# A change to a kernel

A Trainium2 kernel in raw Bass. Each change is traced through the code before it is run; then its result is given, and at the end why.

## The inputs

From the reference program:

~~~python
D_MODEL = 1024
BATCH = 1
SEQ = 256
DEPTH = 1
HEAD_DIM = 64
ROT_DIM = HEAD_DIM // 4
ROPE_THETA = 500000.0
N_HEADS_A = 8
MOBA_BLOCK = 256
MOBA_TOPK = 3
MOBA_CHUNK = 64
DIL_PAIRS = ((128, 1), (512, 4), (2048, 16))
HEADS_PER_GROUP_B = 4
N_HEADS_B = HEADS_PER_GROUP_B * len(DIL_PAIRS)
WIDTH_A = N_HEADS_A * HEAD_DIM
WIDTH_B = N_HEADS_B * HEAD_DIM
WIDTH_B_OUT = HEADS_PER_GROUP_B * HEAD_DIM
IN_COLS = 3 * WIDTH_A + 3 * WIDTH_B + 2 * D_MODEL
N_EXPERTS = 32
TOP_K = 4
D_FF = D_MODEL
SWIGLU_LIMIT = 7.0
SWIGLU_ALPHA = 1.702
EXPERT_BLOCK = 128
NORM_EPS = 1e-5
kernel_name = "moba_dilated_gated_moe_hybrid"
_drawn_inputs = setup_inputs
def setup_inputs(seed: int = 0) -> dict:
    key = jax.random.key(seed)
    ks = jax.random.split(key, 20)
    f32 = jnp.float32
    nrm = lambda k, shape, s: jax.random.normal(k, shape, f32) * s
    L, D, E, F = DEPTH, D_MODEL, N_EXPERTS, D_FF
    return {
        "x": nrm(ks[0], (BATCH, SEQ, D), 1.0),
        "ln_mix_g": 1.0 + nrm(ks[1], (L, D), 0.02),
        "w_in": nrm(ks[2], (L, D, IN_COLS), D ** -0.5),
        "b_gate_a": nrm(ks[3], (L, D), 0.02),
        "b_gate_b": nrm(ks[4], (L, D), 0.02),
        "w_o_a": nrm(ks[5], (L, WIDTH_A, D), WIDTH_A ** -0.5),
        "w_o_b": nrm(ks[6], (L, WIDTH_B_OUT, D), WIDTH_B_OUT ** -0.5),
        "w_out": nrm(ks[7], (L, D, D), D ** -0.5),
        "ln_ffn_g": 1.0 + nrm(ks[8], (L, D), 0.02),
        "w_router": nrm(ks[9], (L, D, E), D ** -0.5),
        "b_router": nrm(ks[10], (L, E), 0.01),
        "w_gate": nrm(ks[11], (L, E, D, F), D ** -0.5),
        "b_gate": nrm(ks[12], (L, E, F), 0.01),
        "w_up": nrm(ks[13], (L, E, D, F), D ** -0.5),
        "b_up": nrm(ks[14], (L, E, F), 0.01),
        "w_down": nrm(ks[15], (L, E, F, D), F ** -0.5),
        "b_down": nrm(ks[16], (L, E, D), 0.01),
        "ln_final_g": 1.0 + nrm(ks[17], (D,), 0.02),
    }
def setup_inputs(seed=0):
    import zlib
    import numpy as np
    out = dict(_drawn_inputs(seed))
    spreads = {}
    factors = {'b_gate_a': 8.0,
     'b_gate_b': 21.472,
     'b_gate': 23.994,
     'b_up': 34.946,
     'b_down': 22.798,
     'ln_final_g': 23.799,
     'ln_mix_g': 2.675,
     'b_router': 3.093}
    for name, (base, spread) in spreads.items():
        noise = np.random.default_rng([zlib.crc32(name.encode()), seed]).standard_normal(out[name].shape)
        drawn = base * np.exp(spread * noise) if base else spread * noise
        out[name] = __import__('jax').numpy.asarray(drawn.astype(out[name].dtype))
    for name, factor in factors.items():
        out[name] = (out[name] * factor).astype(out[name].dtype)
    return out
~~~

## The kernel

This version passes the check below. Parts that the changes do not touch are left out, as marked.

~~~python
from contextlib import ExitStack
import concourse.bass as bass
from concourse import mybir
P = 128
D = 1024
KT = D // P
SEQ = 256
NB = SEQ // P
HD = 64
HEADS_A = 8
HEADS_G = 4
DILATIONS = (1, 4, 16)
# ... lines 13 to 18 left out
SCALE = HD ** -0.5
# ... lines 20 to 27 left out
PARTS = 4
# ... lines 29 to 47 left out
CHUNK = 512
# ... lines 49 to 52 left out
CHUNK_COL = [0, 512, 1024, 1536, 2048, 2560, 3072, 3584, 3840, 4352, 4864, 5376]
QA, KA, QB, KB = 0, 4, 8, 14
C_ID, C_TRI, C_ONE, C_IOTA, C_EID, C_COS, C_SIN, C_PAIR, C_FAR, C_IOTF = 0, 128, 256, 384, 448, 449, 481, 513, 577, 705
N_CONST = 769
# ... lines 57 to 84 left out
        at = MASK_A[b][0]
# ... lines 86 to 89 left out
    return c, m
def layer(nc, x, ln_mix_g, w_in, b_gate_a, b_gate_b, w_o_a, w_o_b, w_out, ln_ffn_g, w_router, b_router,
          w_gate, b_gate, w_up, b_up, w_down, b_down, ln_final_g, consts, masks, out):
    ctx = ExitStack()
    def sb(name, shape, dt=F32):
        return ctx.enter_context(nc.sbuf_tensor(name, shape, dt))
    def sem(name):
# ... lines 97 to 103 stand in the diff
        wd = sb("wd", [P, KT, D])
        ht_at = nc.sbuf_base + (-nc.sbuf_base) % 32
        h_t = sb("h_t", [P, KT, SEQ])
        pool = [nc.alloc_sbuf_tensor_at(f"pool{n}", [P, RUN, D], F32, offset=pool_at + n * RUN * D * 4) for n in range(7)]
        slots = [wu[:, 0:4, :], wu[:, 4:8, :], wd[:, 0:4, :], wd[:, 4:8, :]]
        slots = [s.rearrange("p a f -> p (a f)").rearrange("p (k c) -> p k c", c=CHUNK) for s in slots]
        w_hi = nc.alloc_sbuf_tensor_at("w_hi", [P, 2, KT, CHUNK], F32R, offset=wg_at)
        w_lo = nc.alloc_sbuf_tensor_at("w_lo", [P, 4, KT, CHUNK], F32R, offset=wg_at + KT * D * 4)
        def as_rows(t):
            return t.rearrange("p s k c -> p (s k c)").rearrange("p (k n) -> p k n", n=D)
        wo_raw, wo_hi, wo_lo = wu[:, 2:8, :], as_rows(w_hi[:, 0:2]), as_rows(w_lo[:, 0:2])[:, 2:8, :]
        wx_raw, wx_lo = wd, as_rows(w_lo[:, 2:4])
        xs = sb("xs", [P, NB, D])
        h_lo = nc.alloc_sbuf_tensor_at("h_lo", [P, NB, KT, P], F32R, offset=pool_at)
        h_hi = nc.alloc_sbuf_tensor_at("h_hi", [P, NB, KT, P], F32R, offset=ht_at)
        o_hi, o_lo = [t[:].rearrange("p b k t -> p (b k t)").rearrange("p (k t) -> p k t", t=SEQ) for t in (h_hi, h_lo)]
        attn_at = nc.sbuf_base + (-nc.sbuf_base) % 32
        attn = sb("attn", [P, 20 * SEQ + N_MASK])
        qk_t = attn[:, 0:20 * SEQ].rearrange("p (k t) -> p k t", t=SEQ)
        msk = attn[:, 20 * SEQ:20 * SEQ + N_MASK]
        mix_t = qk_t[:, 0:8, :]
        gates_at = nc.sbuf_base + (-nc.sbuf_base) % 32
        gates = sb("gates", [P, 2, KT, SEQ])
        o_at = nc.sbuf_base + (-nc.sbuf_base) % 32
        o_t = sb("o_t", [P, 6, SEQ])
        work_at = nc.sbuf_base + (-nc.sbuf_base) % 32
        work = sb("work", [P, 4608])
        v_tok = sb("v_tok", [P, NB, 1280])
        slot_wv = nc.alloc_sbuf_tensor_at("slot_wv", [P, RUN, D], F32, offset=work_at + 2560 * 4)
        mix_lo = nc.alloc_sbuf_tensor_at("mix_lo", [P, KT, SEQ], F32R, offset=attn_at)
        mix_ha = nc.alloc_sbuf_tensor_at("mix_ha", [P, 6, SEQ], F32R, offset=o_at)
        mix_hb = nc.alloc_sbuf_tensor_at("mix_hb", [P, 2, SEQ], F32R, offset=attn_at + 24 * SEQ * 4)
        mix_hi = [mix_ha[:, k, :] for k in range(6)] + [mix_hb[:, k, :] for k in range(2)]
# ... lines 137 to 142 stand in the diff
        rot_a = work[:, 1024:1152]
        rot_b = work[:, 1152:1280]
        probs = [work[:, 0:768], work[:, 768:1536]]
        masked = [work[:, 1536:2304], work[:, 2304:3072]]
        p_t = [work[:, 3072:3840], work[:, 3840:4608]]
        cst = sb("cst", [P, N_CONST])
        rows = sb("rows", [24, P])
        rows_at = nc.sbuf_base + (-nc.sbuf_base) % 32
        rows_f = sb("rows_f", [2, RUN * P])
        cols = sb("cols", [P, 32])
        bias_at = nc.sbuf_base + (-nc.sbuf_base) % 32
        bias_raw = sb("bias_raw", [P, 2, 512])
        bias_tab = nc.alloc_sbuf_tensor_at("bias_tab", [P, 2, 512], F32R, offset=bias_at)
        w_rt = sb("w_rt", [P, KT, E])
        b_rt = sb("b_rt", [P, E])
        stat = sb("stat", [P, 64])
        ring = [attn[:, 8 * SEQ:24 * SEQ].rearrange("p (k c) -> p k c", c=D), slot_wv]
# ... lines 160 to 163 left out
        x_rows, g_act, sig = work[:, 1792:2304], v_tok[:, 1, 768:1280], attn[:, 24 * SEQ:26 * SEQ]
# ... lines 165 to 167 left out
        b_dn = [o_t[0:E, 5, :], work[0:E, 2304:2560], w_rt[0:E].rearrange("p k e -> p (k e)"), work[0:E, 384:640]]
        x_g = o_t[:, 3:5, :].rearrange("p a t -> p (a t)").rearrange("p (k c) -> p k c", c=SLOTS)
        a_t = o_t[:, 0:2, :].rearrange("p a t -> p (a t)").rearrange("p (k c) -> p k c", c=SLOTS)
        sel_ts = [o_t[:, 2, :], o_t[:, 5, :]]
        sel = work[:, 0:128].rearrange("p (b c) -> p b c", c=SLOTS)
        pick_bias = nc.alloc_sbuf_tensor_at("pick_bias", [P, 2 * SLOTS], F32R, offset=work_at + 128 * 4)
        bias_hi = nc.alloc_sbuf_tensor_at("bias_hi", [P, 2, 512], F32R, offset=gates_at + 12 * SEQ * 4)
        sel_p = work[:, 1536:1792].rearrange("p (b c) -> p b c", c=2 * SLOTS)
        iota_o = work[:, 256:320]
        pick = [work[:, at:at + 128].rearrange("p (k e) -> p k e", e=E) for at in (384, 512)]
        pick_p = work[:, 640:768].rearrange("p (k e) -> p k e", e=E)
        logits = work[:, 768:832].rearrange("p (b e) -> p b e", e=E)
        chosen = work[:, 832:896].rearrange("p (b e) -> p b e", e=E)
        prob = work[:, 896:960].rearrange("p (b e) -> p b e", e=E)
        pos = work[:, 960:1024].rearrange("p (b e) -> p b e", e=E)
        prob_t = work[0:E, 1024:1280]
        tab = work[0:E, 1280:1344]
        offs = work[:, 1344:1360]
        top_v = work[:, 1400:1416]
        top_f = work[:, 1416:1424]
        top_e = work[:, 1424:1432]
        top_i = sb("top_i", [P, NB, 8], U32)
        over_i = sb("over_i", [1, 20], I32)
        ps = ctx.enter_context(nc.psum_tensor("ps", [P, 8, 512], F32))
        G, U, X, DN, Y = 0, 1, 2, 3, 4
        PROJ = ((0, 1), (4, 5))
# ... lines 194 to 197 left out
        COPIED_BEFORE = (0, 0, 2, 4, 6, 9, 11, 13)
        ident = cst[:, C_ID:C_ID + P]
        tri = cst[:, C_TRI:C_TRI + P]
        ones = cst[:, C_ONE:C_ONE + P]
        iota = cst[:, C_IOTA:C_IOTA + 64]
        tri_far, iota_far = cst[:, C_FAR:C_FAR + P], cst[:, C_IOTF:C_IOTF + 64]
        pairs_id = cst[:, C_PAIR:C_PAIR + 64].rearrange("p (h e) -> p h e", e=E)
# ... lines 205 to 211 stand in the diff
        wx_hi_ready, wx_lo_ready, row_used = sem("wx_hi_ready"), sem("wx_lo_ready"), sem("row_used")
        mix_hi_ready, mix_lo_ready = sem("mix_hi_ready"), sem("mix_lo_ready")
        ld_ring = [sem(f"ld_ring{s}") for s in range(RING)]
        ld_last = [sem(f"ld_last{r}") for r in range(3)]
        ld_part = {n: [sem(f"ld_part{n}_{r}") for r in first_rows(n)[1:]] for n in range(RING, RING + PIECES)}
        parts_used = sem("parts_used")
        halved = {E * PIECES - 3: [sem(f"ld_third_last{r}") for r in range(2)], E * PIECES - 2: [sem(f"ld_second_last{r}") for r in range(2)]}
        o_hi_ready, o_lo_ready = sem("o_hi_ready"), sem("o_lo_ready")
        oproj_done, oproj_a_done, wout_done = sem("oproj_done"), sem("oproj_a_done"), sem("wout_done")
        sq_act, sq_res, sq_fin = sem("sq_act"), sem("sq_res"), sem("sq_fin")
        sq_done, var_ready, rstd_ready, xn_ready = sem("sq_done"), sem("var_ready"), sem("rstd_ready"), sem("xn_ready")
        neg_half = sem("neg_half")
        rows_turned, cols_ready = sem("rows_turned"), sem("cols_ready")
        x_turned, h_ready, h_lo_ready = sem("x_turned"), sem("h_ready"), sem("h_lo_ready")
        hi_ready, lo_ready = sem("hi_ready"), sem("lo_ready")
        proj_done, proj_read = sem("proj_done"), sem("proj_read")
# ... lines 228 to 232 left out
        gate_done, gate_read = sem("gate_done"), sem("gate_read")
        gates_ready = sem("gates_ready")
# ... lines 235 to 258 left out
        win_v = w_in[0].rearrange("(k p) n -> p k n", p=P)
# ... lines 260 to 290 left out
        def _(sp):
            sp.dma_start(xs[:, 0, :], x_v[0]).then_inc(ld_x[0], 16)
            def chunk(c):
                if c >= 4:
                    sp.wait_ge(proj_done, NB * (c - 3))
                n = V_CHUNKS[c][1] if c in V_CHUNKS else CHUNK
                sp.dma_start(slots[c % 4][:, :, 0:n], win_v[:, :, CHUNK_COL[c]:CHUNK_COL[c] + n])\
                  .then_inc(ld_chunk[c % 4], 16)
# ... lines 299 to 310 stand in the diff
            sp.dma_start(rows_f[:], ln_ffn_g[0].rearrange("(j c) -> j c", c=RUN * P)).then_inc(ld_rows, 16)
            chunk(4)
            sp.dma_start(msk, masks).then_inc(ld_msk, 16)
            for part in range(2):
                for h in range(2):
                    at = 2 * E * part + E * h
# ... lines 317 to 338 left out
            sp.wait_ge(oproj_done, KT)
# ... lines 340 to 362 left out
            for q in range(4):
                sp.dma_start(b_dn[q], b_down[0][:, SEQ * q:SEQ * q + SEQ]).then_inc(ld_bdn, 16)
# ... lines 365 to 377 left out
            sp.dma_start(g_fin, ln_final_g.rearrange("(a d) -> a d", a=1).broadcast_to([P, D])).then_inc(ld_gfin, 16)
# ... lines 379 to 392 left out
            sp.wait_ge(stored, 64)
        @block.gpsimd
        def _(pool):
            pool.memset(stat[:, 60:62], -0.5).then_inc(neg_half, 1)
            pool.wait_ge(neg_half, 1)
            for n in range(3 * NB):
# ... lines 399 to 406 stand in the diff
                    i = PARTS * (c - N_CHUNKS) + q
                    act.activation(wo_hi[:, i, :], wo_raw[:, i, :], ACT.Copy).then_inc(hi_ready, 1)
                    return
                n = V_CHUNKS[c][1] if c in V_CHUNKS else CHUNK
                act.activation(w_hi[:, c % 2, 2 * q:2 * q + 2, 0:n], slots[c % 4][:, 2 * q:2 * q + 2, 0:n], ACT.Copy)\
                   .then_inc(hi_ready, 1)
            def chunk_loaded(c):
# ... lines 414 to 448 stand in the diff
                    act.wait_ge(row_max, s + 1)
                    act.activation(probs[u % 2][:, at:at + w], masked[u % 2][:, at:at + w], ACT.Exp,
                                   bias=stat[:, 20 + (s % 4):21 + (s % 4)], scale=SCALE,
                                   accum_out=stat[:, 24 + (s % 4):25 + (s % 4)]).then_inc(exp_done, 1)
            def evac_o(t):
                act.wait_ge(pv_done, tile_end[t] + 1)
                act.activation(o_t[:, t, :], ps[:, PV, SEQ * (t % 2):SEQ * (t % 2) + SEQ], ACT.Copy).then_inc(o_ready, 1)
            def split_biases():
                act.wait_ge(ld_bias, 16 * 8)
                act.activation(bias_hi[2 * E:P], bias_raw[2 * E:P], ACT.Copy).then_inc(bias_hi_ready, 1)
                act.activation(bias_tab[0:2 * E], bias_raw[0:2 * E], ACT.Copy).then_inc(bias_hi_ready, 1)
            def starts_late(u):
                return u % 2 == 0 and u // 2 in LATE
            act.wait_ge(cols_ready, 2)
            tiles_out = 0
            for u in range(N_UNITS):
# ... lines 465 to 468 left out
                for c, q in parts_after(u):
# ... lines 470 to 472 left out
                    split_hi(c, q)
# ... lines 474 to 482 left out
                if u == 8:
                    split_biases()
            def split_o(t0, t1):
                act.wait_ge(o_ready, t1)
                act.activation(o_hi[:, t0:t1, :], o_t[:, t0:t1, :], ACT.Copy).then_inc(o_hi_ready, 1)
            act.wait_ge(gate_done, 16)
# ... lines 489 to 506 stand in the diff
            split_row(4)
            for k in (2, 3):
                act.wait_ge(row_used, k - 1)
                split_row(k)
                if k == 2:
                    split_row(5)
            split_row(6)
            split_row(7)
            def square_residual(b, h):
# ... lines 516 to 519 left out
                act.activation(work[:, 1792:2304], xs[:, b, 512 * h:512 * h + 512], ACT.Square, scale=D ** -0.5,
                               accum_out=stat[:, 44 + n:45 + n]).then_inc(sq_res, 1)
            def turned_residual(b, h):
                act.wait_ge(x_turned, 4 + 2 * b + h + 1)
                act.activation(h_t[:, 4 * h:4 * h + 4, P * b:P * b + P],
                               ps[:, 6 + h, :].rearrange("p (k t) -> p k t", t=P), ACT.Copy).then_inc(ht_act, 1)
# ... lines 526 to 532 left out
            for b in range(NB):
                act.wait_ge(rt_exp_in, b + 1)
                act.activation(top_e[:, 4 * b:4 * b + 4], top_v[:, 8 * b:8 * b + 4], ACT.Exp,
                               bias=stat[:, 30 + b:31 + b], accum_out=stat[:, 32 + b:33 + b]).then_inc(rt_exp, 1)
            def item_sigmoid(n):
                act.wait_ge(g_ready, n + 1)
                act.activation(sig, g_act, ACT.Sigmoid, scale=ALPHA).then_inc(sig_done, 1)
            def turned_selection(count, bank=DN, dst=sel_ts[0]):
                act.wait_ge(sel_turned, count)
                act.activation(dst, ps[:, bank, 0:SEQ], ACT.Copy).then_inc(sel_t_ready, 1)
            def gathered_out(n):
                act.wait_ge(gathered, n + 1)
                act.activation(x_rows, ps[:, X, :], ACT.Copy).then_inc(x_rows_ready, 1)
            def turned_activation(n, dst=a_t):
                act.wait_ge(a_turned, n + 1)
                act.activation(dst.rearrange("p (h j) c -> p j h c", h=2),
                               ps[:, G, :].rearrange("p (j h c) -> p j h c", h=2, c=SLOTS), ACT.Copy)\
                   .then_inc(a_t_ready, 1)
            def item_out(n, used):
                act.wait_ge(pieces_used, used)
                act.activation(y_bufs[0], ps[:, DN, :], ACT.Copy).then_inc(y_ready, 1)
            def expert(n):
                if n == 0:
                    act.wait_ge(prob_turned, 1)
                    act.activation(prob_t, ps[0:E, DN, 0:SEQ], ACT.Copy).then_inc(prob_t_ready, 1)
# ... lines 558 to 565 left out
            def last_pair():
# ... lines 567 to 576 left out
                act.activation(y_bufs[1][0:SLOTS], ps[0:SLOTS, U, :], ACT.Copy).then_inc(y_ready, 1)
# ... lines 578 to 591 left out
            for b in range(NB):
                act.wait_ge(combined, (count + E) * 4 - (2 * NB - 2 - 2 * b))
                act.activation(work[:, D * b:D * b + D], ps[:, Y + 2 * b:Y + 2 * b + 2, :].rearrange("p h c -> p (h c)"), ACT.Square,
                               scale=D ** -0.5, accum_out=stat[:, 50 + b:51 + b]).then_inc(sq_fin, 1)
            act.wait_ge(rstd_ready, 2 * NB + 1)
            act.wait_ge(y_gained, 1)
            act.activation(y_out[:, 0, 0:512], xs[:, 0, 0:512], ACT.Copy, scale=stat[:, 16:17]).then_inc(fin_act, 1)
            act.wait_ge(rstd_ready, 3 * NB)
            act.wait_ge(y_gained, 2)
            act.activation(y_out[:, 1, 512:1024], xs[:, 1, 512:1024], ACT.Copy, scale=stat[:, 17:18]).then_inc(fin_act, 1)
            act.wait_ge(fin_act, 2)
            act.dma_start(out_v[1][:, 512:1024], y_out[:, 1, 512:1024]).then_inc(stored, 16)
        @block.tensor
        def _(pe):
            def turn(out_ap, in_ap):
                n = in_ap.shape[0]
                return pe.transpose(out_ap, in_ap, ident[0:n, 0:n])
            pe.wait_ge(ld_cst, 16)
# ... lines 610 to 619 stand in the diff
                nonlocal qk_turns
                for b in range(NB):
                    pe.wait_ge(rotated, qk_turns + 1)
                    if qk_turns >= 2:
                        pe.wait_ge(qk_ready, qk_turns - 1)
                    for k in range(4):
                        mm = turn(ps[:, 2 + b, P * k:P * k + P], stage[b][:, P * k:P * k + P])
                    mm.then_inc(qk_turned, 1)
                    qk_turns += 1
            def lo_by_hi(c, b, bank, n, last=False):
                pe.wait_ge(h_lo_ready, 2 * (b + 1))
                for k in range(KT):
                    mm = pe.matmul(ps[:, bank, 0:n], h_lo[:, b, k, :], w_hi[:, c % 2, k, 0:n],
                                   start=False, stop=(last and k == KT - 1))
                return mm
            def hi_by_lo(c, b, bank, n, last=False):
                for k in range(KT):
                    if k % 2 == 0:
                        pe.wait_ge(lo_ready, PARTS * c + k // 2 + 1)
# ... lines 639 to 663 stand in the diff
                    turn(ps[:, 7, 0:24], rows[:])
                    for r in range(RUN):
                        mm = turn(ps[:, 7, 24 + 2 * r:26 + 2 * r], every_fourth(rows_f, r))
                    mm.then_inc(rows_turned, 1)
                n = V_CHUNKS[c][1] if c in V_CHUNKS else CHUNK
                for b in range(NB):
                    bank = PROJ[c % 2][b]
                    if c >= 2:
                        pe.wait_ge(proj_read, NB * (c - 2) + b + 1)
                    for k in range(KT):
                        if k % 4 == 0:
                            pe.wait_ge(h_ready, 2 * b + k // 4 + 1)
                        if k % 2 == 0:
                            pe.wait_ge(hi_ready, PARTS * c + k // 2 + 1)
                        pe.matmul(ps[:, bank, 0:n], h_hi[:, b, k, :], w_hi[:, c % 2, k, 0:n], start=(k == 0), stop=False)
                    if b == 0:
                        lo_by_hi(c, b, bank, n)
                        mm = hi_by_lo(c, b, bank, n, last=True)
                    else:
                        hi_by_lo(c, b, bank, n)
                        mm = lo_by_hi(c, b, bank, n, last=True)
                    mm.then_inc(proj_done, 1)
# ... lines 686 to 704 left out
            def scores(q):
                if COPIED_BEFORE[q]:
                    pe.wait_ge(p_ready, COPIED_BEFORE[q])
                elif q == 1:
                    pe.wait_ge(proj_read, NB * 8)
# ... lines 710 to 713 left out
            def gate_tile(t, ks=range(KT)):
                c = GATE_CHUNK0 + t // 4
                if ks[0] == 0:
                    if t % 4 == 0:
                        pe.wait_ge(hi_ready, PARTS * (c + 1))
                        pe.wait_ge(lo_ready, PARTS * (c + 1))
                    if t >= 2:
                        pe.wait_ge(gate_read, t - 1)
                    elif t == 0:
                        pe.wait_ge(proj_read, NB * 7)
                cut = slice(P * (t % 4), P * (t % 4) + P)
                for k in ks:
                    pe.matmul(ps[:, t % 2, 0:SEQ], w_hi[:, c % 2, k, cut], h_hi[:, :, k, :], start=(k == 0), stop=False)
                    pe.matmul(ps[:, t % 2, 0:SEQ], w_hi[:, c % 2, k, cut], h_lo[:, :, k, :], start=False, stop=False)
                    mm = pe.matmul(ps[:, t % 2, 0:SEQ], w_lo[:, c % 4, k, cut], h_hi[:, :, k, :],
                                   start=False, stop=(k == KT - 1))
                if ks[-1] == KT - 1:
# ... lines 731 to 752 left out
            pe.wait_ge(cols_ready, 2)
# ... lines 754 to 777 left out
            def mixer_a(m):
                if m < 2:
                    pe.wait_ge(gate_read, 15 + m)
# ... lines 781 to 785 left out
            pe.wait_ge(lo_ready, PARTS * (N_CHUNKS + 1))
            pe.wait_ge(o_lo_ready, 1)
            mixer_a(0)
            for m in range(KT):
# ... lines 790 to 793 left out
                if m == 0:
                    pe.wait_ge(lo_ready, PARTS * (N_CHUNKS + 1) + 2)
                    pe.wait_ge(o_lo_ready, 2)
                mixer_product(m, range(4, 6), slice(SEQ, 2 * SEQ)).then_inc(oproj_done, 1)
# ... lines 798 to 948 left out
            def five(t, first=False):
                def landed(rounds):
                    return (t * PER_TURN + (rounds + 1)) * 16
                for i in range(FIVE):
# ... lines 953 to 966 left out
                    if opening:
                        pe.wait_ge(tab_ready, 1)
                        pe.matmul(ps[:, Y + 2, 0:33], ones[0:E, :], tab[:, 0:33], start=True, stop=True).then_inc(tab_done, 1)
# ... lines 970 to 981 left out
                    product(2, n, DN, a_t, i * PIECES + 4, landed, bias=False, opening=first,
# ... lines 983 to 991 left out
            def last_pair():
# ... lines 993 to 1012 left out
                product(2, LAST, DN, a_t, at(LAST, 2), landed_once, bias=False, between=last_turns)
                pe.wait_ge(a_t_ready, LAST + 2)
                product(2, LAST + 1, U, x_g, at(LAST + 1, 2), landed_once, bias=False, between=half_combined)
# ... lines 1016 to 1023 left out
            with pe.If(count > 0):
                with pe.Fori(0, count) as k:
# ... lines 1026 to 1033 left out
                    pe.wait_ge(a_t_ready, n + 1)
                    product(2, n, DN, a_t, E * PIECES + 4, landed_over, bias=False)
                    pe.wait_ge(y_ready, n + 2)
                    turn_selection(n + 1)
                    combine(n + 1)
        @block.vector
        def _(dve):
# ... lines 1041 to 1059 stand in the diff
            def spread(col, n):
                return col.rearrange("p (k a) -> p k a", a=1).broadcast_to([P, n[0], n[1]])
            def input_out(b):
                for h in range(2):
                    dve.wait_ge(x_turned, 2 * b + h + 1)
# ... lines 1065 to 1077 stand in the diff
                    dve.wait_ge(hi_ready, PARTS * c + q + 1)
                    dve.tensor_tensor(wo_lo[:, i, :], wo_raw[:, i, :], wo_hi[:, i, :], ALU.subtract).then_inc(lo_ready, 1)
                    return
                n = V_CHUNKS[c][1] if c in V_CHUNKS else CHUNK
# ... lines 1082 to 1093 stand in the diff
            turned_out = 0
            def qk_out(c):
                nonlocal turned_out
                t0 = QK_CHUNKS[c]
                for b in range(NB):
                    dve.wait_ge(qk_turned, turned_out + 1)
                    dve.tensor_copy(qk_t[:, t0:t0 + 4, P * b:P * b + P],
                                    ps[:, 2 + b, :].rearrange("p (k t) -> p k t", t=P)).then_inc(qk_ready, 1)
                    turned_out += 1
            for c in range(8):
                for q in range(PARTS):
                    split_lo(c + 1, q)
                if c == 7:
                    dve.wait_ge(rows_turned, 2)
                    dve.tensor_copy(cols[:, 0:24], ps[:, 7, 0:24])
                    dve.tensor_copy(cols[:, 24:32].rearrange("p (j r) -> p r j", r=RUN),
                                    ps[:, 7, 24:32].rearrange("p (r j) -> p r j", r=RUN)).then_inc(cols_ready, 1)
                if c in QK_CHUNKS:
                    for b in range(NB):
                        dve.wait_ge(proj_read, NB * c + b + 1)
                        s = stage[b].rearrange("p (h d) -> p h d", d=HD)
                        ra = rot_a.rearrange("p (h d) -> p h d", d=ROT)
                        rb = rot_b.rearrange("p (h d) -> p h d", d=ROT)
                        cos = cst[:, C_COS + ROT * b:C_COS + ROT * b + ROT].rearrange("p (a d) -> p a d", a=1)
                        sin = cst[:, C_SIN + ROT * b:C_SIN + ROT * b + ROT].rearrange("p (a d) -> p a d", a=1)
                        if steps:
                            dve.wait_ge(rotated, seen)
                        dve.tensor_tensor(ra, s[:, :, 0:ROT], cos.broadcast_to([P, 8, ROT]), ALU.mult).then_inc(rot_step, 1)
                        dve.tensor_tensor(rb[:, :, 0:8], s[:, :, 8:16], sin[:, :, 0:8].broadcast_to([P, 8, 8]), ALU.mult)\
                           .then_inc(rot_step, 1)
                        dve.tensor_tensor(rb[:, :, 8:16], s[:, :, 0:8], sin[:, :, 8:16].broadcast_to([P, 8, 8]), ALU.mult)\
# ... lines 1125 to 1127 left out
                        dve.tensor_tensor(s[:, :, 0:ROT], ra, rb, ALU.add).then_inc(rotated, 1)
# ... lines 1129 to 1131 left out
            dve.wait_ge(cols_ready, 2)
# ... lines 1133 to 1135 left out
            def row_maxima(u):
# ... lines 1137 to 1144 left out
                for n, (b, at, w, mk) in enumerate(unit_rows(u)):
                    s = n_soft[u] + n
                    dve.tensor_tensor_reduce(masked[u % 2][:, at:at + w], flat[:, at:at + w], msk[:, mk:mk + w],
                                             1.0, HIDE, ALU.add, ALU.max, stat[:, 28 + n:29 + n]).then_inc(soft_step, 1)
# ... lines 1149 to 1152 left out
                    dve.tensor_scalar(stat[:, 20 + (s % 4):21 + (s % 4)], stat[:, 28 + n:29 + n], -SCALE, None, ALU.mult)\
                       .then_inc(row_max, 1)
            def divide(u):
                nonlocal soft_steps
                for n, (b, at, w, _m) in enumerate(unit_rows(u)):
                    s = n_soft[u] + n
                    dve.wait_ge(exp_done, s + 1)
                    dve.reciprocal(stat[:, 34 + (s % 4):35 + (s % 4)], stat[:, 24 + (s % 4):25 + (s % 4)]).then_inc(soft_step, 1)
# ... lines 1161 to 1163 left out
                    dve.tensor_scalar(pr, pr, stat[:, 34 + (s % 4):35 + (s % 4)], None, ALU.mult).then_inc(probs_ready, 1)
# ... lines 1165 to 1175 left out
            for u in range(N_UNITS):
# ... lines 1177 to 1181 left out
                else:
                    if u // 2 + 1 < N_UNITS // 2 and u // 2 + 1 not in LATE:
                        row_maxima(u + 2)
                    for c, q in held + parts_after(u):
                        split_lo(c, q)
                    held = []
                probs_out(u)
                if u == 6:
                    dve.wait_ge(ld_small, 16 * 2)
                    dve.tensor_tensor(w_rt[:], w_rt[:], spread(cols[:, 24:32], (KT, E)), ALU.mult).then_inc(w_rt_ready, 1)
                if u == 8:
                    dve.wait_ge(bias_hi_ready, 1)
                    dve.tensor_tensor(bias_tab[2 * E:P], bias_raw[2 * E:P], bias_hi[2 * E:P], ALU.subtract)\
                       .then_inc(bias_lo_ready, 1)
            def split_o(n, t0, t1):
                dve.wait_ge(o_hi_ready, n)
                dve.tensor_tensor(o_lo[:, t0:t1, :], o_t[:, t0:t1, :], o_hi[:, t0:t1, :], ALU.subtract)\
                   .then_inc(o_lo_ready, 1)
            dve.wait_ge(gate_done, 16)
            split_o(1, 0, 5)
            split_lo(N_CHUNKS + 1, 0)
# ... lines 1203 to 1209 stand in the diff
                dve.tensor_tensor(tb, ps[:, MIX[m % 4], SEQ:2 * SEQ], gates[:, 1, m, :], ALU.mult).then_inc(mix_step, 1)
                dve.wait_ge(mix_step, 2 * m + 2)
                dve.tensor_tensor(mix_t[:, m, :], ta, tb, ALU.add).then_inc(mix_ready, 1)
            def mixed_lo(m):
                dve.wait_ge(mix_hi_ready, m + 1)
                dve.tensor_tensor(mix_lo[:, m, :], mix_t[:, m, :], mix_hi[m], ALU.subtract).then_inc(mix_lo_ready, 1)
            def split_row(k):
                dve.wait_ge(wx_hi_ready, split_at[k] + 1)
                dve.tensor_tensor(wx_lo[:, k, :], wx_raw[:, k, :], wx_hi[k], ALU.subtract).then_inc(wx_lo_ready, 1)
            for m in range(KT):
# ... lines 1220 to 1224 left out
            mixed_lo(KT - 1)
# ... lines 1226 to 1228 left out
            def step(ins):
                nonlocal rt
                rt += 1
                ins.then_inc(rt_step, 1)
                dve.wait_ge(rt_step, rt)
            def residual(b, h):
                q = slice(512 * h, 512 * h + 512)
                dve.wait_ge(wout_done, 2 * b + h + 1)
                dve.tensor_tensor(xs[:, b, q], xs[:, b, q], ps[:, 2 + 2 * b + h, :], ALU.add).then_inc(res_ready, 1)
                dve.wait_ge(res_ready, 2 * b + h + 1)
            def residual_norm(b):
                dve.wait_ge(sq_res, 2 * b + 2)
                dve.tensor_scalar(stat[:, 8 + b:9 + b], stat[:, 44 + 2 * b:45 + 2 * b], stat[:, 45 + 2 * b:46 + 2 * b], EPS,
                                  ALU.add, ALU.add).then_inc(var_ready, 1)
            def choose(b):
                dve.wait_ge(logit_done, b + 1)
                dve.wait_ge(rstd_ready, NB + b + 1)
                lg, tv = logits[:, b, :], top_v[:, 8 * b:8 * b + 8]
                step(dve.scalar_tensor_tensor(lg, ps[:, b, 0:E], stat[:, 14 + b:15 + b], b_rt[:], ALU.mult, ALU.add))
# ... lines 1248 to 1251 left out
                dve.tensor_reduce(chosen[:, b, :], pick[b].rearrange("p k e -> p e k"), AX.X, ALU.add).then_inc(chosen_ready, 1)
                dve.tensor_scalar(stat[:, 30 + b:31 + b], tv[:, 0:1], -1.0, None, ALU.mult).then_inc(rt_exp_in, 1)
            def weigh(b):
                dve.wait_ge(rt_exp, b + 1)
                step(dve.reciprocal(stat[:, 40 + b:41 + b], stat[:, 32 + b:33 + b]))
                step(dve.tensor_scalar(top_e[:, 4 * b:4 * b + 4], top_e[:, 4 * b:4 * b + 4], stat[:, 40 + b:41 + b], None, ALU.mult))
                if b:
                    dve.wait_ge(prob_ready, b)
                step(dve.tensor_tensor(pick_p, pick[b], spread(top_e[:, 4 * b:4 * b + 4], (TOP_K, E)), ALU.mult))
                dve.tensor_reduce(prob[:, b, :], pick_p.rearrange("p k e -> p e k"), AX.X, ALU.add).then_inc(prob_ready, 1)
            def select_first(b, pos_ap):
                dve.tensor_scalar(sel[:, b, :], iota_far, pos_ap[:, 0:1], stat[:, 14 + b:15 + b], ALU.is_equal, ALU.mult)\
# ... lines 1264 to 1289 left out
            def select(n, e, slot_ids=iota_b):
                dve.tensor_tensor(sel, slot_ids, at_expert(pos, e), ALU.is_equal).then_inc(sel_step, 1)
                dve.wait_ge(sel_step, n)
                dve.tensor_tensor(sel, sel, rstd_b, ALU.mult).then_inc(sel_ready, 1)
            def select_p(n, e, slot_ids=iota):
                out = sel_p.rearrange("p b (h c) -> p b h c", c=SLOTS)
                ids = slot_ids.rearrange("p (b h c) -> p b h c", b=1, h=1).broadcast_to([P, NB, 2, SLOTS])
                for tab_ap, op in ((pos, ALU.is_equal), (prob, ALU.mult)):
                    of = tab_ap[:, :, bass.ds(e, 1)].rearrange("p b (h c) -> p b h c", c=1).broadcast_to([P, NB, 2, SLOTS])
                    ins = dve.tensor_tensor(out, ids if op == ALU.is_equal else out, of, op)
                    if op == ALU.is_equal:
                        ins.then_inc(selp_step, 1)
                        dve.wait_ge(selp_step, n + 1)
                    else:
                        ins.then_inc(selp_ready, 1)
            def gathered_out(n):
                dve.wait_ge(xg_turned, n + 1)
                dve.tensor_tensor(x_g.rearrange("p (h j) c -> p j h c", h=2),
                                  ps[:, X, :].rearrange("p (j h c) -> p j h c", h=2, c=SLOTS),
                                  gain, ALU.mult).then_inc(xg_ready, 1)
            def gate_part(n, used):
# ... lines 1311 to 1313 left out
                dve.tensor_tensor(g_act, g_act, sig, ALU.mult).then_inc(g_step, 1)
            def up_part(n, used):
# ... lines 1316 to 1319 left out
                dve.scalar_tensor_tensor(a_rows, u_act, 1.0, g_act, ALU.add, ALU.mult).then_inc(act_ready, 1)
            dve.wait_ge(xg_turned, 1)
            for h in range(2):
                dve.tensor_tensor(x_g[:, 4 * h:4 * h + 4, :],
                                  ps[:, X, :].rearrange("p (j h c) -> p j h c", h=2, c=SLOTS)[:, :, h, :],
                                  gain[:, :, h, :], ALU.mult).then_inc(xg_ready if h else xg_half, 1)
# ... lines 1326 to 1332 left out
            dve.tensor_reduce(tab[:, 32:33], tab[:, 33:36], AX.X, ALU.add).then_inc(nov_ready, 1)
            dve.wait_ge(nov_ready, 1)
            def overflow_table():
# ... lines 1336 to 1342 left out
                dve.tensor_scalar(tab[:, 16:32], tab[:, 16:32], cst[0:E, C_EID:C_EID + 1], None, ALU.mult).then_inc(tab_ready, 1)
# ... lines 1344 to 1396 left out
            def final_norm(b):
                dve.wait_ge(sq_fin, b + 1)
                dve.tensor_scalar(stat[:, 10 + b:11 + b], stat[:, 50 + b:51 + b], EPS, None, ALU.add).then_inc(var_ready, 1)
            for b in range(NB):
                q = slice(512 * b, 512 * b + 512)
                final_norm(b)
                dve.tensor_tensor(xs[:, b, q], ps[:, Y + 3 * b, :], g_fin[:, q], ALU.mult).then_inc(y_gained, 1)
            for b in (1, 0):
                q = slice(512 - 512 * b, 1024 - 512 * b)
                dve.wait_ge(rstd_ready, 2 * NB + b + 1)
# ... lines 1407 to 1426 left out
~~~

## The check

Each version is built for the chip and then run in the instruction-level simulator with its race detector on. The run must end, and the outputs must be finite and agree with the reference within bounds. A version can fail by a data race, a semaphore race, a deadlock, NaN or inf, wrong values, a read of memory that it has not written, or a refusal by the build. The simulator fills memory that was never written with NaN and refuses most reads of bytes that still belong to an earlier tile.

## Change 1, to the kernel above

~~~diff
--- before.py
+++ after.py
@@ -97,7 +97,7 @@
         return ctx.enter_context(nc.semaphore(name))
     with ctx:
         pool_at = nc.sbuf_base + (-nc.sbuf_base) % 32
-        xn = sb("xn", [P, NB, D])
+        low_rows = sb("low_rows", [P, NB, D])
         wg_at = nc.sbuf_base + (-nc.sbuf_base) % 32
         wg = sb("wg", [P, KT, D])
         wu = sb("wu", [P, KT, D])
@@ -137,6 +137,7 @@
         wx_two = nc.alloc_sbuf_tensor_at("wx_two", [P, 2, D], F32R, offset=work_at + 512 * 4)
         wx_four = nc.alloc_sbuf_tensor_at("wx_four", [P, RUN, D], F32R, offset=gates_at)
         wx_hi = [wx_two[:, k % 2, :] for k in range(4)] + [wx_four[:, k, :] for k in range(4)]
+        diag, rstd_all = o_t[:, 4, :], o_t[:, 5, :]
         mix_ab = [work[:, 0:512], v_tok[:, 1, 768:1280]]
         slot_gt = nc.alloc_sbuf_tensor_at("slot_gt", [P, RUN, D], F32, offset=gates_at)
         stage = [work[:, 0:512], work[:, 512:1024]]
@@ -205,7 +206,8 @@
         ld_x = [sem(f"ld_x{b}") for b in range(NB)]
         ld_tables = sem("ld_tables")
         ld_mix, ld_cst, ld_msk, ld_rows, ld_small = sem("ld_mix"), sem("ld_cst"), sem("ld_msk"), sem("ld_rows"), sem("ld_small")
-        ld_first = [sem(f"ld_first{q}") for q in range(PARTS)]
+        ld_quarter = [[sem(f"ld_quarter{c}_{q}") for q in range(PARTS)] for c in range(2)]
+        diag_ready, spread_done, spread_ready, gates_scaled = sem("diag_ready"), sem("spread_done"), sem("spread_ready"), sem("gates_scaled")
         ld_chunk = [sem(f"ld_chunk{s}") for s in range(4)]
         ld_wo, ld_gfin, ld_bdn = sem("ld_wo"), sem("ld_gfin"), sem("ld_bdn")
         ld_wout = [sem(f"ld_wout{h}") for h in range(2)]
@@ -299,12 +301,17 @@
             def piece(n, e):
                 m, j = n % PIECES // 2, n % 2
                 sp.dma_start(ring[n % RING][:], expert_v[m][e, j]).then_inc(ld_ring[n % RING], 16)
+            def quarter(c, q):
+                sp.dma_start(slots[c][:, 2 * q:2 * q + 2, :], win_v[:, 2 * q:2 * q + 2, CHUNK_COL[c]:CHUNK_COL[c] + CHUNK])\
+                  .then_inc(ld_quarter[c][q], 16)
+            quarter(0, 0)
             sp.dma_start(xs[:, 1, :], x_v[1]).then_inc(ld_x[1], 16)
-            sp.dma_start(cst[:, 0:P], consts[:, 0:P]).then_inc(ld_cst, 16)
+            for q in range(1, PARTS):
+                quarter(0, q)
             for q in range(PARTS):
-                sp.dma_start(slots[0][:, 2 * q:2 * q + 2, :], win_v[:, 2 * q:2 * q + 2, 0:CHUNK]).then_inc(ld_first[q], 16)
+                quarter(1, q)
             sp.dma_start(cst[:, P:N_CONST], consts[:, P:N_CONST]).then_inc(ld_tables, 16)
-            for c in range(1, 4):
+            for c in range(2, 4):
                 chunk(c)
             for r in range(1, 3):
                 sp.dma_start(rows[8 * r:8 * r + 8, :], row_v[r]).then_inc(ld_rows, 16)
@@ -399,8 +406,15 @@
                 pool.wait_ge(var_ready, n + 1)
                 pool.tensor_tensor(stat[:, 12 + n:13 + n], stat[:, 6 + n:7 + n], stat[:, 60:61], ALU.pow)\
                     .then_inc(rstd_ready, 1)
+                if n == NB - 1:
+                    pool.wait_ge(spread_ready, 1)
+                    for t in range(2 * KT):
+                        pool.wait_ge(gate_read, t + 1)
+                        z = gates[:, t // KT, t % KT, :]
+                        pool.tensor_tensor(z, z, rstd_all, ALU.mult).then_inc(gates_scaled, 1)
         @block.scalar
         def _(act):
+            act.dma_start(cst[:, 0:P], consts[:, 0:P]).then_inc(ld_cst, 16)
             act.dma_start(rows[0:8, :], row_v[0]).then_inc(ld_mix, 16)
             def split_hi(c, q):
                 if c >= N_CHUNKS:
@@ -414,35 +428,49 @@
                 if c == N_CHUNKS:
                     act.wait_ge(ld_wo, 32)
                 else:
-                    act.wait_ge(ld_chunk[c % 4], 16 * (c // 4 + (c % 4 > 0)))
+                    act.wait_ge(ld_chunk[c % 4], 16 * (c // 4 + (c % 4 > 1)))
             def split_hi_chunk(c):
                 chunk_loaded(c)
                 for q in range(PARTS):
                     split_hi(c, q)
-            act.wait_ge(ld_x[1], 16)
-            act.activation(work[:, 1024:2048], xs[:, 1, :], ACT.Square, accum_out=stat[:, 1:2]).then_inc(sq_act, 1)
+            def squares(b):
+                act.wait_ge(ld_x[b], 16)
+                if b:
+                    act.wait_ge(sq_act, b)
+                act.activation(work[:, 1024:2048], xs[:, b, :], ACT.Square, accum_out=stat[:, b:b + 1]).then_inc(sq_act, 1)
+            def split_quarter(c, q):
+                act.wait_ge(ld_quarter[c][q], 16)
+                split_hi(c, q)
+            squares(0)
+            split_quarter(0, 0)
+            squares(1)
+            for q in range(1, PARTS):
+                split_quarter(0, q)
             for q in range(PARTS):
-                act.wait_ge(ld_first[q], 16)
-                split_hi(0, q)
-            split_hi_chunk(1)
+                split_quarter(1, q)
             qk_seen = 0
             for c in range(8):
                 for b in range(NB):
                     act.wait_ge(proj_done, NB * c + b + 1)
+                    rstd = stat[:, 12 + b:13 + b]
+                    if c == 0:
+                        act.wait_ge(rstd_ready, b + 1)
                     if c in QK_CHUNKS:
                         if qk_seen >= 2:
                             act.wait_ge(qk_turned, qk_seen - 1)
-                        act.activation(stage[b], ps[:, PROJ[c % 2][b], :], ACT.Copy).then_inc(proj_read, 1)
+                        act.activation(stage[b], ps[:, PROJ[c % 2][b], :], ACT.Copy, scale=rstd).then_inc(proj_read, 1)
                         qk_seen += 1
                     else:
                         at, n = V_CHUNKS[c]
-                        act.activation(v_tok[:, b, at:at + n], ps[:, PROJ[c % 2][b], 0:n], ACT.Copy).then_inc(proj_read, 1)
+                        act.activation(v_tok[:, b, at:at + n], ps[:, PROJ[c % 2][b], 0:n], ACT.Copy, scale=rstd).then_inc(proj_read, 1)
+                if c == 2:
+                    act.wait_ge(spread_done, 1)
+                    act.activation(rstd_all, ps[:, 6, 0:SEQ], ACT.Copy).then_inc(spread_ready, 1)
                 if c + 2 <= GATE_CHUNK0:
                     split_hi_chunk(c + 2)
             def evac_gate(t):
                 act.wait_ge(gate_done, t + 1)
-                act.activation(gates[:, t // 8, t % 8, :], ps[:, t % 2, 0:SEQ], ACT.Identity,
-                               bias=cols[:, 8 + t:9 + t]).then_inc(gate_read, 1)
+                act.activation(gates[:, t // KT, t % KT, :], ps[:, t % 2, 0:SEQ], ACT.Copy).then_inc(gate_read, 1)
             def exps(u):
                 for n, (b, at, w, _m) in enumerate(unit_rows(u)):
                     s = n_soft[u] + n
@@ -489,18 +517,25 @@
             split_o(0, 5)
             split_hi(N_CHUNKS + 1, 0)
             split_hi(N_CHUNKS + 1, 1)
+            act.wait_ge(gates_scaled, 16)
             evac_o(5)
             split_o(5, 6)
-            act.wait_ge(gate_read, 16)
-            for v in (gates[:, :, 0:2, :], gates[:, :, 2:KT, :]):
-                act.activation(v, v, ACT.Sigmoid).then_inc(gates_ready, 1)
+            def sigmoids(m):
+                for g in range(2):
+                    z = gates[:, g, m, :]
+                    act.activation(z, z, ACT.Sigmoid, bias=cols[:, 8 + KT * g + m:9 + KT * g + m]).then_inc(gates_ready, 1)
             def split_row(k):
                 act.activation(wx_hi[k], wx_raw[:, k, :], ACT.Copy).then_inc(wx_hi_ready, 1)
+            sigmoids(0)
+            sigmoids(1)
             act.wait_ge(p_turned, N_UNITS)
             act.wait_ge(ld_wout[0], 16)
             split_row(0)
+            sigmoids(2)
             split_row(1)
             for m in range(KT):
+                if m + 3 < KT:
+                    sigmoids(m + 3)
                 act.wait_ge(mix_ready, m + 1)
                 act.activation(mix_hi[m], mix_t[:, m, :], ACT.Copy).then_inc(mix_hi_ready, 1)
             act.wait_ge(ld_wout[1], 16)
@@ -610,10 +645,10 @@
             pe.wait_ge(ld_mix, 16)
             turn(ps[:, 6, 0:8], rows[0:8, :]).then_inc(rows_turned, 1)
             def turn_input(b):
-                pe.wait_ge(xn_ready, b + 1)
+                pe.wait_ge(ld_x[b], 16)
                 for h in range(2):
                     for k in range(4):
-                        mm = turn(ps[:, 2 + 2 * b + h, P * k:P * k + P], xn[:, b, P * (4 * h + k):P * (4 * h + k) + P])
+                        mm = turn(ps[:, 2 + 2 * b + h, P * k:P * k + P], xs[:, b, P * (4 * h + k):P * (4 * h + k) + P])
                     mm.then_inc(x_turned, 1)
             qk_turns = 0
             def turn_qk(c):
@@ -639,25 +674,45 @@
                     mm = pe.matmul(ps[:, bank, 0:n], h_hi[:, b, k, :], w_lo[:, c % 4, k, 0:n],
                                    start=False, stop=(last and k == KT - 1))
                 return mm
+            def first_hi(b, q):
+                pe.wait_ge(hi_ready, q + 1)
+                pe.wait_ge(h_ready, 2 * b + q // 2 + 1)
+                for k in (2 * q, 2 * q + 1):
+                    pe.matmul(ps[:, PROJ[0][b], :], h_hi[:, b, k, :], w_hi[:, 0, k, :], start=(k == 0), stop=False)
+            def first_low(b, h):
+                pe.wait_ge(h_lo_ready, 2 * b + h + 1)
+                for k in range(4 * h, 4 * h + 4):
+                    pe.matmul(ps[:, PROJ[0][b], :], h_lo[:, b, k, :], w_hi[:, 0, k, :], start=False, stop=False)
+            def first_rest(q):
+                pe.wait_ge(lo_ready, q + 1)
+                for k in (2 * q, 2 * q + 1):
+                    for b in range(NB):
+                        mm = pe.matmul(ps[:, PROJ[0][b], :], h_hi[:, b, k, :], w_lo[:, 0, k, :], start=False, stop=(k == KT - 1))
+                        if k == KT - 1:
+                            mm.then_inc(proj_done, 1)
             turn_input(0)
+            first_hi(0, 0)
             turn_input(1)
-            for q in range(PARTS):
-                pe.wait_ge(hi_ready, q + 1)
-                for b in range(NB):
-                    pe.wait_ge(h_ready, 2 * b + q // 2 + 1)
-                    for k in (2 * q, 2 * q + 1):
-                        pe.matmul(ps[:, PROJ[0][b], :], h_hi[:, b, k, :], w_hi[:, 0, k, :], start=(k == 0), stop=False)
+            first_hi(1, 0)
             for b in range(NB):
-                lo_by_hi(0, b, PROJ[0][b], CHUNK)
-            for k in range(KT):
-                if k % 2 == 0:
-                    pe.wait_ge(lo_ready, k // 2 + 1)
-                for b in range(NB):
-                    mm = pe.matmul(ps[:, PROJ[0][b], :], h_hi[:, b, k, :], w_lo[:, 0, k, :], start=False, stop=(k == KT - 1))
-                    if k == KT - 1:
-                        mm.then_inc(proj_done, 1)
-            pe.wait_ge(ld_tables, 16)
+                first_hi(b, 1)
+            first_low(0, 0)
+            for b in range(NB):
+                first_hi(b, 2)
+            first_low(0, 1)
+            for b in range(NB):
+                first_hi(b, 3)
+            first_rest(0)
+            first_low(1, 0)
+            first_low(1, 1)
+            for q in range(1, PARTS):
+                first_rest(q)
             for c in range(1, 8):
+                if c == 2:
+                    pe.wait_ge(ld_tables, 16)
+                    pe.wait_ge(diag_ready, NB)
+                    pe.wait_ge(cols_ready, 1)
+                    pe.matmul(ps[:, 6, 0:SEQ], ones, diag, start=True, stop=True).then_inc(spread_done, 1)
                 if c == 7:
                     pe.wait_ge(ld_rows, 48)
                     pe.wait_ge(cols_ready, 1)
@@ -1041,19 +1096,6 @@
             def variance(n):
                 dve.tensor_scalar(stat[:, 6 + n:7 + n], stat[:, n:n + 1], 1.0 / D, EPS, ALU.mult, ALU.add)\
                    .then_inc(var_ready, 1)
-            def normalise(n, b):
-                dve.wait_ge(rstd_ready, n + 1)
-                dve.tensor_scalar(xn[:, b, :], xs[:, b, :], stat[:, 12 + n:13 + n], None, ALU.mult)\
-                   .then_inc(xn_ready, 1)
-            dve.wait_ge(ld_x[0], 16)
-            dve.tensor_tensor_reduce(work[:, 0:1024], xs[:, 0, :], xs[:, 0, :], 1.0, 0.0, ALU.mult, ALU.add,
-                                     stat[:, 0:1]).then_inc(sq_done, 1)
-            dve.wait_ge(sq_done, 1)
-            variance(0)
-            normalise(0, 0)
-            dve.wait_ge(sq_act, 1)
-            variance(1)
-            normalise(1, 1)
             dve.wait_ge(rows_turned, 1)
             dve.tensor_copy(cols[:, 0:8], ps[:, 6, 0:8]).then_inc(cols_ready, 1)
             dve.wait_ge(cols_ready, 1)
@@ -1065,13 +1107,12 @@
                     dve.tensor_tensor(h_hi[:, b, 4 * h:4 * h + 4, :],
                                       ps[:, 2 + 2 * b + h, :].rearrange("p (k t) -> p k t", t=P),
                                       spread(cols[:, 4 * h:4 * h + 4], (4, P)), ALU.mult).then_inc(h_ready, 1)
-            def input_rest(b):
-                for h in range(2):
-                    dve.wait_ge(h_ready, 2 * b + h + 1)
-                    for k in range(4 * h, 4 * h + 4):
-                        ins = dve.scalar_tensor_tensor(h_lo[:, b, k, :], ps[:, 2 + 2 * b + h, P * (k % 4):P * (k % 4) + P],
-                                                       cols[:, k:k + 1], h_hi[:, b, k, :], ALU.mult, ALU.subtract)
-                    ins.then_inc(h_lo_ready, 1)
+            def input_rest(b, h):
+                dve.wait_ge(h_ready, 2 * b + h + 1)
+                for k in range(4 * h, 4 * h + 4):
+                    ins = dve.scalar_tensor_tensor(h_lo[:, b, k, :], ps[:, 2 + 2 * b + h, P * (k % 4):P * (k % 4) + P],
+                                                   cols[:, k:k + 1], h_hi[:, b, k, :], ALU.mult, ALU.subtract)
+                ins.then_inc(h_lo_ready, 1)
             def split_lo(c, q):
                 if c >= N_CHUNKS:
                     i = PARTS * (c - N_CHUNKS) + q
@@ -1082,12 +1123,21 @@
                 dve.wait_ge(hi_ready, PARTS * c + q + 1)
                 dve.tensor_tensor(w_lo[:, c % 4, 2 * q:2 * q + 2, 0:n], slots[c % 4][:, 2 * q:2 * q + 2, 0:n],
                                   w_hi[:, c % 2, 2 * q:2 * q + 2, 0:n], ALU.subtract).then_inc(lo_ready, 1)
+            input_out(0)
+            input_rest(0, 0)
+            input_out(1)
+            input_rest(0, 1)
+            split_lo(0, 0)
+            input_rest(1, 0)
+            input_rest(1, 1)
             for b in range(NB):
-                input_out(b)
+                dve.wait_ge(sq_act, b + 1)
+                variance(b)
+            for q in range(1, PARTS):
+                split_lo(0, q)
             for b in range(NB):
-                input_rest(b)
-            for q in range(PARTS):
-                split_lo(0, q)
+                dve.wait_ge(rstd_ready, b + 1)
+                dve.tensor_scalar(diag[:, P * b:P * b + P], ident, stat[:, 12 + b:13 + b], None, ALU.mult).then_inc(diag_ready, 1)
             dve.wait_ge(ld_tables, 16)
             steps = 0
             seen = 0
@@ -1203,7 +1253,7 @@
             split_lo(N_CHUNKS + 1, 1)
             split_o(2, 5, 6)
             def mixed(m):
-                dve.wait_ge(gates_ready, 1 if m < 2 else 2)
+                dve.wait_ge(gates_ready, 2 * m + 2)
                 dve.wait_ge(oproj_done, m + 1)
                 ta, tb = mix_ab[m % 2][:, 0:SEQ], mix_ab[m % 2][:, SEQ:2 * SEQ]
                 dve.tensor_tensor(ta, ps[:, MIX[m % 4], 0:SEQ], gates[:, 0, m, :], ALU.mult).then_inc(mix_step, 1)
~~~

### Trace

1. Hunks in order.
- `xn` is renamed `low_rows`, same shape.
- `diag, rstd_all = o_t[:, 4, :], o_t[:, 5, :]` are views of existing space.
- Semaphores: four `ld_first` give way to eight `ld_quarter`, plus `diag_ready`, `spread_done`, `spread_ready`, `gates_scaled`.
- SP loads chunks 0 and 1 in quarters. `cst[:, 0:P]` moves to the ACT queue.
- Pool multiplies 16 gate tiles by `rstd_all`.
- ACT takes both squares, applies `scale=rstd` on evacuation, copies bank 6 to `rstd_all`, and splits the sigmoids per m.
- PE transposes `xs` directly, reorders chunk 0, and adds a ones-by-diag matmul into bank 6.
- DVE loses the normalise steps, reorders the input splits, and writes `diag`.
- `mixed` waits on `2 * m + 2`.

2. Algebra. `h_hi + h_lo` is now x times the gain, without rstd. For c 0..7 tokens lie on partitions, and both `act.activation` forms carry `scale=rstd` with `stat[:, 12+b:13+b]`, so q, k and v are normalised. Gate tiles have tokens on the free axis. The matmul gives out[m, n] = sum over k of ones[k, m]·diag[k, n] = rstd[n], with 128 columns per b. Pool computes z·rstd and then `ACT.Sigmoid` adds `cols[:, 8 + KT*g + m]`. With t = 8g+m that is the old column 8+t. The bias stays outside the rstd factor, as it must.

3. Does `low_rows` need a writer? `h_lo` sits at `pool_at` over it, 2·8·128·4 = 8192 bytes, the full size of `low_rows`. DVE writes `h_lo` before PE reads it, and the printed lines never read `low_rows` by name. Nothing unwritten is read there.

4. Chunk loading counts. Chunk 1 no longer increments `ld_chunk[1]`. `chunk_loaded` waits 16·(c//4 + (c%4 > 1)): c=2 gives 16, c=4 gives 16 (first increment of slot 0), c=5 gives 16 (first of slot 1), c=6 gives 32, c=9 gives 32, c=11 gives 48 (chunks 3, 7, 11). All agree with the increments. Each `ld_quarter` semaphore has one DMA, so partial completions cannot mix.

5. In-place splitting. `w_lo` starts at `wg_at + KT*D*4`, the address of `wu`, and each 16 KiB piece equals `slots[c]`. DVE `split_lo(0, 0)` overwrites the raw quarter only after `hi_ready` 1, when ACT has read it. `chunk(4)` waits `proj_done` 2, reached on the last k=7 matmul for b=1, after every chunk 0 read.

6. PE opening against DVE. PE: `turn_input(0)`, giving `x_turned` 1, 2; `first_hi(0,0)` needs `hi_ready` 1 and `h_ready` 1; `turn_input(1)`; `first_hi(1,0)` needs `h_ready` 3. DVE: `input_out(0)` gives `h_ready` 1, 2; `input_rest(0,0)` gives `h_lo_ready` 1; `input_out(1)` needs `x_turned` 3, 4, which hang on `ld_x[1]` and on `first_hi(0,0)`, whose inputs exist. `input_rest(0,1)` gives 2, `split_lo(0,0)` gives `lo_ready` 1, then `h_lo_ready` 3 and 4. `first_low(b,h)` waits 2b+h+1, so (0,0)=1, (0,1)=2, (1,0)=3, (1,1)=4: each count names the right piece. `first_rest(q)` takes `lo_ready` q+1. No cycle.

7. Does every product of chunk 0 occur once? `first_hi` covers q 0..3 for both b, `first_low` covers h 0, 1 for both, `first_rest` covers q 0..3. `start=(k == 0)` falls only on the first matmul in banks 0 and 1. The transposes between them go to banks 4 and 5, another zero region, so the has_written bits of the open groups stand. Stop is at k=7, with `proj_done` 1 for b=0 and 2 for b=1.

8. Banks 4 and 5 hold the turned x for b=1 and also serve chunk 1. The first chunk 1 matmul follows `first_low(1, 1)`, which waited `h_lo_ready` 4; DVE's last read of those banks precedes that increment. Banks 2 and 3 are likewise free before `turn_qk`.

9. Squares and rstd. ACT `squares(1)` waits `sq_act` 1 before rewriting `work[:, 1024:2048]`. DVE waits `sq_act` 1, then 2, for the variances, and this also orders `rot_a`/`rot_b` after the scratch writes. Pool waits `var_ready` 1, 2. ACT waits `rstd_ready` b+1 at c=0, and later chunks use the same values. DVE's variances do not depend on ACT's c=0 evacuation, so that wait is met. Later rstd results go to columns 14 upward, away from 12 and 13. Copy from PSUM with a [P, 1] scale is legal: ACTIVATE takes scale as a pointer operand.

10. Identity now arrives by the ACT queue. PE waits `ld_cst` 16. DVE reads `ident` for `diag` after `rows_turned` 1, incremented by a PE transpose behind that wait, so the load is ordered before the read. `ones` is read by PE after `ld_tables` at c=2. The printed chunk 1 work needs no table on PE beyond the identity.

11. Bank 6. It held the turned gain rows; PE waits `cols_ready` 1, so DVE has read them. The spread matmul writes 256 fp32, half a bank. ACT reads after `spread_done`. Could PE reuse bank 6 too soon? Chunk 7, b=1 waits `proj_read` 12, incremented by ACT after its c=2 spread copy. ScalarE is strict FIFO by the Trainium skill's tensor-engine page, so all PE work after chunk 7 is behind that copy. Chunks 3 to 7 print only banks 0 to 5 and 7.

12. `diag` and `rstd_all` lifetimes. `evac_o(4)` overwrites `diag` on ACT, which already waited `spread_done`. `evac_o(5)` overwrites `rstd_all`; before it stands `act.wait_ge(gates_scaled, 16)`. Can this wait hang? Pool needs `spread_ready` 1 and `gate_read` 1..16. In the old text ACT waited `gate_read` 16 shortly after, with no `evac_gate` between, so all 16 evacuations are issued earlier. Pool's next step, n=2, needs `var_ready` 3 from the residual, which comes later still. No deadlock.

13. Pool tile accesses. t=0: `gates[:, 0, 0]` after `gate_read` 1; t=9: `gates[:, 1, 1]` after 10; t=15: `gates[:, 1, 7]` after 16. All operands are SBUF, legal for GpSimd, and each instruction touches its own partitions on each core. `bias_hi` overlays tiles 12 to 15, but Pool touches tile 12 only after its evacuation. That evacuation's order against DVE's `bias_hi` read is in lines left out, and is untouched.

14. Sigmoids. m=0, 1, 2 come before the loop and 3..7 at loop m=0..4, each ahead of the wait on `mix_ready`. `gates_ready` reaches 2m+2 exactly when both gates of m are done; m=7 needs 16, and 16 are issued. `wx_four` overlays gates only from `split_row(4)`, after `mix_ready` 8, when DVE's reads are finished. The bias columns are covered by ACT's `cols_ready` 2 wait.

15. Direct reads of `xs`: PE waits `ld_x[b]`. DVE first rewrites `xs` in `residual`, behind `wout_done`, long after transposes and squares. The semaphore total grows by eight; its sum cannot be formed from the printed lines.

16. Weighing. No fault found. The riskiest new access is Pool's read of `rstd_all` in `o_t[:, 5, :]` against `evac_o(5)`, closed by `act.wait_ge(gates_scaled, 16)`. What remains is unseen use of removed names or of the old `gates_ready` counts. The forecast is a pass.

Verdict before the run: it passes the check (chance of passing: 90 in 100).

### Result

The version failed with a data race.

~~~text
RaceCondition: Single-core race (core 0)
READ(w_hi_56) without proper synchronization with prior op WRITE(w_hi_56) which is Activation instruction #8, but this READ is only synchronized with Activation instructions through #7.
Prior Instruction I-676 : ACT Activation wait:S[ld_quarter0_3]>=16 out=[dt.float32r@w_hi_56_set+3072:[[8192, 128], [1, 1024]]] in=[dt.float32@wu_set+3072:[[8192, 128], [1, 1024]], 0, 1, 0] func=ActivationFunctionType.Copy  update:S[hi_ready]++1
Current Instruction I-1407 :  PE Matmult out=[dt.float32@ps_set:[[4096, 128], [1, 512]]] in=[dt.float32r@w_hi_56_set+3072:[[8192, 128], [1, 512]], dt.float32r@h_lo_58_set+768:[[2048, 128], [1, 128]]] start_tensor_calc=False stop_tensor_calc=False tile_size=(128, 128) tile_position=(0, 0) 
~~~

## Trying a fix

ACT instruction #8, I-676, is the `split_quarter(0, 3)` copy: it waits `ld_quarter0_3` and writes `w_hi[:, 0, 6:8, :]`, offset 3072 = 6·512, raising `hi_ready` to 4. The PE matmul I-1407 reads that offset with `h_lo` at 768 = 6·128, so b=0, k=6: it belongs to `first_low(0, 1)`. That helper waits only `h_lo_ready` 2. The latest `hi_ready` wait before it is 3, from `first_hi(b, 2)`; it covers k up to 5 and #7. The change set `first_low(0, 1)` ahead of `first_hi(b, 3)`, which brings the wait for 4. A repair can put that wait before k=6. Swapping the two does so with existing waits. `first_low(0, 0)` needs 2 and has it; `first_low(1, 0)` and `first_low(1, 1)` follow the wait for 4, so no other call slips.

~~~diff
--- before.py
+++ after.py
@@ -700,7 +700,7 @@
             for b in range(NB):
                 first_hi(b, 2)
-            first_low(0, 1)
             for b in range(NB):
                 first_hi(b, 3)
+            first_low(0, 1)
             first_rest(0)
             first_low(1, 0)
~~~

`first_hi(0, 3)` now waits `hi_ready` 4 before `first_low(0, 1)` reads k=6 and 7. ACT reaches that count without needing any PE chunk 0 product, so no cycle arises, and every product still occurs once with unchanged start and stop flags. No count or space total moves. The remaining risk is a second fault hidden behind this early stop, likely in the gate scaling or in lines left out; the printed orders there hold, so a pass is expected. Chance of passing: 86 in 100.

The patched version passed the check.

The run confirms that the swap removes the race and that no second fault lay behind it for this check; the patched version was not run on a chip. The patch cures the fault, since PE now passes `hi_ready` 4 before `first_low(0, 1)`. It gives up only that call's place ahead of `first_hi(b, 3)`. A `hi_ready` wait inside `first_low` was another place; it was not tried.

## Why change 1 failed

A matmul's read of what another engine wrote needs a wait that covers that write, for each operand; the code and the message decide this. Before the change, the loop over all four `hi_ready` values stood before `lo_by_hi(0, ...)`. The Trainium skill's architecture overview says that engines synchronise only through semaphores, so on a chip, if quarter 3 is late, the matmuls for k = 6 and 7 could read whatever bytes `w_hi` held before the copy. That harm was not run.

The trace in hindsight. Step 6 went wrong. It checked `first_low(b,h)` only against `h_lo_ready` ("each count names the right piece") and took the other operand, `w_hi[:, 0, k, :]`, as ready. Step 7 then counted that every product occurs once and never asked in what order relative to the `hi_ready` waits.

The printed calls showed it: with `range(4 * h, 4 * h + 4)` at h = 1 the reads reach k = 7, while the highest `hi_ready` passed is 3, worth 2·3 = 6 values of k.

The removed block ran all four quarter waits before any low product, and the helper it called, `lo_by_hi`, has no weight wait of its own. The trace did not list that lost ordering. Step 16's "No fault found" fell with it.

To carry over. When matmuls are interleaved with the waits that used to precede them all, carry the highest value passed of each semaphore at each call and compare it, for each of the two operands separately, with the last index that the call reads. A wait on another semaphore covers an operand as well, if its increment is itself ordered after that operand's write.
